# Gated linear and differential attention layers with adaptive RMS normalization

A Trainium2 kernel in Tile, and a series of changes to it. Each change is traced through the code, then its result is given.

The kernel runs `L` layers over units of 512 rows; six Python generators, interleaved by `run_streams` on a modelled clock and by `need`/`done` events, fix the order in which instructions are written. `prep_gen` normalizes and transposes a unit into `hhi` and `hlo`, `dense_gen` projects it with three-term F32R products, `gla_gen` runs the gated scan, and `qk_gen` with `attn_gen` does the differential attention. TensorE accumulates in the PSUM tags `acc`, `sc`, `tp` and `po`; VectorE and ScalarE evacuate them, GpSimd helps to combine in SBUF, and the sync queue moves weights, keys, values and rows. Semaphores are generated from the tile accesses. A tile waits for a slot of its tag, so slots cannot deadlock as long as everything a first write waits for stands earlier in code order.

## The inputs

The reference program's inputs, by name, type and shape:

~~~text
x: float32 [1, 2048, 1024]
c: float32 [1, 1024]
w_ada: float32 [2, 1024, 3072]
b_ada: float32 [2, 3072]
norm_g: float32 [2, 1024]
w_in: float32 [2, 1024, 3600]
conv_w: float32 [2, 4, 1024]
w_gk: float32 [2, 16, 256]
b_gk: float32 [2, 256]
gla_norm_g: float32 [2, 128]
qn_g: float32 [2, 64]
kn_g: float32 [2, 64]
lam_q1: float32 [2, 64]
lam_k1: float32 [2, 64]
lam_q2: float32 [2, 64]
lam_k2: float32 [2, 64]
diff_norm_g: float32 [2, 128]
w_out: float32 [2, 1024, 1024]
~~~

## The kernel

This version passes the check below.

~~~python
import math
from contextlib import ExitStack
import concourse.bass as bass
import concourse.tile as tile
from concourse import mybir
from concourse.masks import make_identity
from concourse._compat import with_exitstack
F32 = mybir.dt.float32
F32R = mybir.dt.float32r
BF16 = mybir.dt.bfloat16
AF = mybir.ActivationFunctionType
ALU = mybir.AluOpType
AX = mybir.AxisListType
PSUM = bass.MemoryType.PSUM
DRAM = bass.MemoryType.DRAM
P = 128
D = 1024
KT = D // P
UT = 512
TT = UT // P
CH = 64
EPS = 1e-6
NEG = -1e30
C_GQ, C_GV, C_GLR, C_GZ, C_D = 0, 512, 1024, 1040, 1552
@with_exitstack
def trunk_kernel(ctx, tc, x, c, w_ada, b_ada, norm_g, w_in, conv_w, w_gk, b_gk, gla_norm_g,
                 qn_g, kn_g, lam_q1, lam_k1, lam_q2, lam_k2, diff_norm_g, w_out, out):
    nc = tc.nc
    L = w_in.shape[0]
    S = x.shape[1]
    NU = S // UT
    xin, outf = x[0], out[0]
    pool = lambda name, bufs, **kw: ctx.enter_context(tc.tile_pool(name=name, bufs=bufs, **kw))
    cst = pool("cst", 1)
    p_h = pool("p_h", 1)
    p_x = pool("p_x", 1)
    p_t = pool("p_t", 6)
    p_raw = pool("p_raw", 4)
    p_w = pool("p_w", 3)
    p_oT = pool("p_oT", 8)
    p_s = pool("p_s", 4)
    p_at = pool("p_at", 2)
    p_kv = pool("p_kv", 5)
    p_q = pool("p_q", 4)
    p_o = pool("p_o", 1)
    p_z = pool("p_z", 3)
    p_sm = pool("p_sm", 4)
    ps_a = pool("ps_a", 4, space=PSUM)
    ps_s = pool("ps_s", 2, space=PSUM)
    ps_t = pool("ps_t", 1, space=PSUM)
    ps_o = pool("ps_o", 1, space=PSUM)
    dram = pool("dram", 1, space=DRAM)
    V, A, G, T = nc.vector, nc.scalar, nc.gpsimd, nc.tensor
    def acc():
        return ps_a.tile([P, 512], F32, tag="acc", name="acc")
    def sc():
        return ps_s.tile([P, 512], F32, tag="sc", name="sc")
    def tp():
        return ps_t.tile([P, 512], F32, tag="tp", name="tp")
    def po():
        return ps_o.tile([P, 512], F32, tag="po", name="po")
    def t2(shape=(P, 512), dt=F32):
        return p_t.tile(list(shape), dt, tag="t2", name="t2")
    ident = cst.tile([P, P], F32, name="ident")
    make_identity(nc, ident)
    ones = cst.tile([P, P], F32, name="ones")
    V.memset(ones, 1.0)
    mhalf = cst.tile([P, 16], F32, name="mhalf")
    V.memset(mhalf, -0.5)
    tri = cst.tile([P, P], F32, name="tri")
    G.memset(tri, 1.0 / 16.0)
    G.affine_select(out=tri, in_=tri, pattern=[[-1, P]], compare_op=ALU.is_gt, fill=0.0, base=0,
                    channel_multiplier=1)
    V.memset(tri[CH:P, 0:CH], 0.0)
    chk = cst.tile([P, 2], F32, name="chk")
    V.memset(chk, 0.0)
    V.memset(chk[0:CH, 0:1], 1.0 / 16.0)
    V.memset(chk[CH:P, 1:2], 1.0 / 16.0)
    mrow = cst.tile([1, P], BF16, name="mrow")
    V.memset(mrow, 0.0)
    V.memset(mrow[:, 0:CH], 1.0)
    mcol = cst.tile([1, CH], BF16, name="mcol")
    V.memset(mcol, NEG)
    R_C, R_N, R_B, R_CW = 0, 8, 8 + 8 * L, 8 + 24 * L
    R_GG, R_Q, R_K, R_DG = 8 + 56 * L, 8 + 57 * L, 8 + 58 * L, 8 + 59 * L
    NR = 8 + 60 * L
    rows = p_s.tile([P, P], F32, tag="s", name="rows")
    if NR < P:
        V.memset(rows, 0.0)
    nc.sync.dma_start(rows[R_C:R_C + 8, :], c.rearrange("o (k p) -> (o k) p", p=P))
    nc.sync.dma_start(rows[R_N:R_N + 8 * L, :], norm_g.rearrange("l (k p) -> (l k) p", p=P))
    for l in range(L):
        nc.sync.dma_start(rows[R_B + 16 * l:R_B + 16 * l + 16, :],
                          b_ada[l, 0:2 * D].rearrange("(k p) -> k p", p=P))
    nc.sync.dma_start(rows[R_CW:R_CW + 32 * L, :], conv_w.rearrange("l j (k p) -> (l j k) p", p=P))
    nc.sync.dma_start(rows[R_GG:R_GG + L, :], gla_norm_g)
    for half in range(2):
        nc.sync.dma_start(rows[R_Q:R_Q + L, half * 64:half * 64 + 64], qn_g)
        nc.sync.dma_start(rows[R_K:R_K + L, half * 64:half * 64 + 64], kn_g)
    nc.sync.dma_start(rows[R_DG:R_DG + L, :], diff_norm_g)
    vec = cst.tile([P, P], F32, name="vec")
    vps = tp()
    T.transpose(vps[:, 0:P], rows, ident)
    V.tensor_copy(vec, vps[:, 0:P])
    cact = cst.tile([P, KT], F32, name="cact")
    A.activation(cact, vec[:, R_C:R_C + KT], AF.Tanh, scale=0.5)
    V.scalar_tensor_tensor(cact, cact, 1.0, vec[:, R_C:R_C + KT], op0=ALU.add, op1=ALU.mult)
    V.tensor_scalar(cact, cact, 0.5, None, op0=ALU.mult)
    class Layer:
        pass
    layers = []
    for l in range(L):
        y = Layer()
        y.lam_init = 0.8 - 0.6 * math.exp(-0.3 * l)
        y.G = cst.tile([P, 1], F32, name=f"G{l}")
        V.scalar_tensor_tensor(y.G, vec[:, R_Q + l:R_Q + l + 1], 0.125, vec[:, R_K + l:R_K + l + 1],
                               op0=ALU.mult, op1=ALU.mult)
        y.gg = cst.tile([P, 1], F32, name=f"gg{l}")
        V.tensor_scalar(y.gg, vec[:, R_GG + l:R_GG + l + 1], 0.5, None, op0=ALU.mult)
        y.dg = cst.tile([P, 1], F32, name=f"dg{l}")
        V.tensor_scalar(y.dg, vec[:, R_DG + l:R_DG + l + 1], 0.5 * (1.0 - y.lam_init), None, op0=ALU.mult)
        y.cw = lambda j, ct, l=l: vec[:, R_CW + 32 * l + 8 * j + ct:R_CW + 32 * l + 8 * j + ct + 1]
        lm = t2((P, 4, 64))
        for i, v_ in enumerate((lam_q1, lam_k1, lam_q2, lam_k2)):
            nc.sync.dma_start(lm[:, i, :], v_[l:l + 1, :].broadcast_to([P, 64]))
        V.tensor_tensor(lm[:, 0, :], lm[:, 0, :], lm[:, 1, :], op=ALU.mult)
        V.tensor_tensor(lm[:, 1, :], lm[:, 2, :], lm[:, 3, :], op=ALU.mult)
        l2 = p_sm.tile([P, 2], F32, tag="l2", name="l2", bufs=1)
        V.tensor_reduce(l2, lm[:, 0:2, :], axis=AX.X, op=ALU.add)
        A.activation(l2, l2, AF.Exp)
        y.nlam = cst.tile([P, 1], F32, name=f"nlam{l}")
        V.tensor_tensor(y.nlam, l2[:, 1:2], l2[:, 0:1], op=ALU.subtract)
        V.tensor_scalar(y.nlam, y.nlam, y.lam_init, None, op0=ALU.subtract)
        layers.append(y)
    def gate_weights(l):
        y = layers[l]
        y.wgk = cst.tile([33, 256], F32, tag="wgk", name=f"wgk{l}")
        nc.sync.dma_start(y.wgk[0:16, :], w_gk[l])
        nc.sync.dma_start(y.wgk[16:32, :], w_gk[l])
        nc.sync.dma_start(y.wgk[32:33, :], b_gk[l:l + 1, :])
        y.wglr = cst.tile([P, KT, 32], F32R, tag="wglr", name=f"wglr{l}")
        gr = t2((P, KT, 16))
        nc.sync.dma_start(gr, w_in[l, :, C_GLR:C_GLR + 16].rearrange("(k p) n -> p k n", p=P))
        V.tensor_copy(y.wglr[:, :, 0:16], gr)
        V.tensor_tensor(y.wglr[:, :, 16:32], gr, y.wglr[:, :, 0:16].bitcast(F32), op=ALU.subtract)
    def ada_part(l, part, wait):
        y = layers[l]
        if part < 2:
            ps = None
        else:
            y.gate = cst.tile([P, D], F32, tag="gate", name=f"gate{l}")
            nc.sync.dma_start(y.gate, b_ada[l:l + 1, 2 * D:3 * D].broadcast_to([P, D]))
        sv = None
        for hf in range(2):
            am = p_x.tile([P, 512], F32, tag="am", name="am", bufs=1)
            for k in range(KT):
                wr = p_raw.tile([P, 512], F32, tag="raw", name="wr")
                nc.sync.dma_start(wr, w_ada[l, k * P:(k + 1) * P, part * D + hf * 512:part * D + hf * 512 + 512])
                if k == 0:
                    V.tensor_scalar(am, wr, cact[:, k:k + 1], None, op0=ALU.mult)
                else:
                    V.scalar_tensor_tensor(am, wr, cact[:, k:k + 1], am, op0=ALU.mult, op1=ALU.add)
                yield ("pe", 0, wait)
            ps = sc()
            if part < 2:
                for j in range(4):
                    T.matmul(ps[:, 2 * j:2 * j + 1], am[:, j * P:(j + 1) * P], ones[:, 0:1], start=True, stop=True)
                c0 = R_B + 16 * l + 8 * part + 4 * hf
                if hf == 0:
                    sv = cst.tile([P, KT], F32, name=f"mod{l}_{part}")
                V.tensor_tensor(sv[:, 4 * hf:4 * hf + 4], ps[:, 0:8].rearrange("p (k o) -> p k o", o=2)[:, :, 0],
                                vec[:, c0:c0 + 4], op=ALU.add)
            else:
                T.matmul(ps, ones, am, start=True, stop=True)
                sl = y.gate[:, hf * 512:hf * 512 + 512]
                V.tensor_tensor(sl, ps, sl, op=ALU.add)
            yield ("pe", 0.9, 1.0)
        if part == 0:
            y.B = sv
        elif part == 1:
            y.A = cst.tile([P, KT], F32, name=f"A{l}")
            V.scalar_tensor_tensor(y.A, sv, 1.0, vec[:, R_N + 8 * l:R_N + 8 * l + 8], op0=ALU.add, op1=ALU.mult)
        done("ada", l, part)
    def ada_first():
        y = layers[0]
        am = p_h.tile([P, 2 * D], F32, tag="hlo", name="am0")
        for k in range(KT):
            wr = p_s.tile([P, 2 * D], F32, tag="s", name="wr0")
            nc.sync.dma_start(wr, w_ada[0, k * P:(k + 1) * P, 0:2 * D])
            if k == 0:
                V.tensor_scalar(am, wr, cact[:, k:k + 1], None, op0=ALU.mult)
            else:
                V.scalar_tensor_tensor(am, wr, cact[:, k:k + 1], am, op0=ALU.mult, op1=ALU.add)
        ps = sc()
        for j in range(2 * KT):
            T.matmul(ps[:, 2 * j:2 * j + 1], am[:, j * P:(j + 1) * P], ones[:, 0:1], start=True, stop=True)
        sv = cst.tile([P, 2 * KT], F32, name="mod0")
        V.tensor_tensor(sv, ps[:, 0:4 * KT].rearrange("p (k o) -> p k o", o=2)[:, :, 0],
                        vec[:, R_B:R_B + 2 * KT], op=ALU.add)
        y.B = sv[:, 0:KT]
        y.A = cst.tile([P, KT], F32, name="A0")
        V.scalar_tensor_tensor(y.A, sv[:, KT:2 * KT], 1.0, vec[:, R_N:R_N + KT], op0=ALU.add, op1=ALU.mult)
        done("ada", 0, 1)
    state = {}
    events = {}
    clock = [0.0]
    def done(*ev):
        events[ev] = clock[0]
    def need(*ev, lag=0.0):
        return ("need", ev, lag)
    def pe(cost, wait=0.0):
        return ("pe", cost, wait)
    def run_streams(streams):
        st = [dict(g=g, ready=0.0, need=None) for g in streams]
        while st:
            for e in st:
                if e["need"] is not None:
                    ev, lag = e["need"]
                    if ev not in events or clock[0] < events[ev] + lag:
                        continue
                    e["need"] = None
                if e["ready"] > clock[0]:
                    continue
                try:
                    y = next(e["g"])
                except StopIteration:
                    st.remove(e)
                    break
                if y[0] == "need":
                    e["need"] = (y[1], y[2])
                else:
                    clock[0] += y[1]
                    e["ready"] = clock[0] + y[2]
                break
            else:
                nxt = []
                for e in st:
                    if e["need"] is not None:
                        ev, lag = e["need"]
                        if ev in events:
                            nxt.append(max(events[ev] + lag, e["ready"]))
                    else:
                        nxt.append(e["ready"])
                assert nxt, [e["need"] for e in st]
                clock[0] = max(min(nxt), clock[0]) + 1e-6
    def split_w(raw):
        hi = p_w.tile([P, 512], F32R, tag="whi", name="whi")
        lo = p_w.tile([P, 512], F32R, tag="wlo", name="wlo")
        A.copy(hi, raw)
        G.tensor_tensor(lo, raw, hi.bitcast(F32), op=ALU.subtract)
        return hi, lo
    def load_w(src, n=None):
        raw = p_raw.tile([P, 512], F32, tag="raw", name="raw")
        dst = raw if n is None else raw.rearrange("p (g n) -> p g n", n=n)
        nc.sync.dma_start(dst, src)
        return raw
    def silu2(dst, ps, shape=(P, 512)):
        th = t2(shape)
        A.activation(th, ps, AF.Tanh, scale=0.5)
        V.scalar_tensor_tensor(dst, th, 1.0, ps, op0=ALU.add, op1=ALU.mult)
    def prep_gen(l, u, xsrc):
        y = layers[l]
        key = l * NU + u
        for pr in range(TT // 2):
            xs = []
            xp = p_s.tile([P, 2, D], F32, tag="s", name="xp")
            nc.sync.dma_start(xp, xsrc(u)[pr * 256:pr * 256 + 256, :].rearrange("(i p) d -> p i d", p=P))
            for i in range(2):
                xt = xp[:, i, :]
                ss = p_sm.tile([P, 1], F32, tag="xss", name="xss")
                junk = t2((P, D), BF16)
                A.activation(junk, xt, AF.Square, accum_out=ss)
                V.tensor_scalar(ss, ss, 1.0 / D, EPS, op0=ALU.mult, op1=ALU.add)
                rs = p_sm.tile([P, 1], F32, tag="xrs", name="xrs")
                G.tensor_tensor(rs, ss, mhalf[:, 0:1], op=ALU.pow)
                V.tensor_scalar(xt, xt, rs, None, op0=ALU.mult)
                xs.append(xt)
            if pr == 0:
                yield need("free_h", key)
                yield need("ada", l, 1)
                state["hhi"] = p_h.tile([P, KT, UT], F32R, tag="hhi", name="hhi")
                state["hlo"] = p_h.tile([P, KT, UT], F32R, tag="hlo", name="hlo")
            else:
                yield pe(0, 8)
            hhi, hlo = state["hhi"], state["hlo"]
            for kk in range(KT // 2):
                ps = tp() if kk % 2 else sc()
                for j in range(2):
                    k = 2 * kk + j
                    for i in range(2):
                        T.transpose(ps[:, j * 256 + i * P:j * 256 + i * P + P], xs[i][:, k * P:(k + 1) * P], ident)
                hf = t2()
                for j in range(2):
                    k = 2 * kk + j
                    A.activation(hf[:, j * 256:j * 256 + 256], ps[:, j * 256:j * 256 + 256], AF.Identity,
                                 scale=y.A[:, k:k + 1], bias=y.B[:, k:k + 1])
                hi = hhi[:, 2 * kk:2 * kk + 2, pr * 256:pr * 256 + 256]
                lo = hlo[:, 2 * kk:2 * kk + 2, pr * 256:pr * 256 + 256]
                hv = hf.rearrange("p (j n) -> p j n", j=2)
                V.tensor_copy(hi, hv)
                V.tensor_tensor(lo, hv, hi.bitcast(F32), op=ALU.subtract)
                yield pe(0.44, 1.2)
        done("h", key)
    def proj_T(l, col, banks):
        hhi, hlo = state["hhi"], state["hlo"]
        for k in range(KT):
            hi, lo = split_w(load_w(w_in[l, k * P:(k + 1) * P, col:col + 512]))
            for j in range(4):
                cs = slice(j * P, (j + 1) * P)
                if k == 0:
                    banks.append(acc())
                T.matmul(banks[j], hi[:, cs], hhi[:, k, :], start=(k == 0), stop=False)
                T.matmul(banks[j], hi[:, cs], hlo[:, k, :], start=False, stop=False)
                T.matmul(banks[j], lo[:, cs], hhi[:, k, :], start=False, stop=(k == KT - 1))
                yield pe(0.65)
    def mm3(bank, ahi, alo, hi, lo, first, last):
        T.matmul(bank, ahi, hi, start=first, stop=False)
        T.matmul(bank, ahi, lo, start=False, stop=False)
        T.matmul(bank, alo, hi, start=False, stop=last)
    def proj_N(load, banks):
        hhi, hlo = state["hhi"], state["hlo"]
        for k in range(KT):
            hi, lo = split_w(load(k))
            for t in range(TT):
                ts_ = slice(t * P, (t + 1) * P)
                if k == 0:
                    banks.append(acc())
                mm3(banks[t], hhi[:, k, ts_], hlo[:, k, ts_], hi, lo, k == 0, k == KT - 1)
                yield pe(0.65)
    def to_oT(blocks, gain):
        ps = tp()
        for t in range(TT):
            T.transpose(ps[:, t * P:(t + 1) * P], blocks[t], ident)
        o2 = p_oT.tile([P, 2, UT], F32R, tag="oT", name="oT")
        A.activation(o2[:, 0, :], ps, AF.Copy, scale=gain)
        V.scalar_tensor_tensor(o2[:, 1, :], ps, gain, o2[:, 0, :].bitcast(F32), op0=ALU.mult, op1=ALU.subtract)
        return o2
    GL = {}
    def conv_evac(l, u, grp, banks):
        y = layers[l]
        halo = state["halo"]
        res = []
        for j in range(4):
            ct = 4 * grp + j
            ub = p_t.tile([P, UT + 4], F32, tag="ub", name="ub", bufs=2)
            V.tensor_copy(ub[:, 0:3], halo[:, ct, :])
            A.copy(ub[:, 3:3 + UT], banks[j])
            V.tensor_copy(halo[:, ct, :], ub[:, UT:UT + 3])
            cv = t2()
            V.tensor_scalar(cv, ub[:, 0:UT], y.cw(0, ct), None, op0=ALU.mult)
            for tap in range(1, 4):
                V.scalar_tensor_tensor(cv, ub[:, tap:tap + UT], y.cw(tap, ct), cv, op0=ALU.mult, op1=ALU.add)
            if ct < 2:
                dst = GL["qT"][:, ct, :]
            else:
                dst = p_q.tile([P, UT], F32, tag="qk", name="uT", bufs=4)
            silu2(dst, cv)
            res.append(dst)
        return res
    def gla_gen(l, u):
        y = layers[l]
        key = l * NU + u
        yield need("h", key, lag=2.0)
        if key:
            yield need("attn", key - 1, 3)
        hhi, hlo = state["hhi"], state["hlo"]
        if u == 0:
            state["halo"] = cst.tile([P, 8, 3], F32, tag="halo", name=f"halo{l}")
            V.memset(state["halo"], 0.0)
            s0 = p_sm.tile([P, 2, P], F32, tag="S", name="S", bufs=3)
            V.memset(s0, 0.0)
            state["S"] = s0
        gps = po()
        for k in range(KT):
            T.matmul(gps[0:32, :], y.wglr[:, k, :], hhi[:, k, :], start=(k == 0), stop=False)
            T.matmul(gps[0:32, :], y.wglr[:, k, :], hlo[:, k, :], start=False, stop=(k == KT - 1))
        gT = p_q.tile([33, 512], F32, tag="qk", name="gT", bufs=4)
        V.memset(gT[32:33, :], 1.0)
        V.tensor_copy(gT[0:32, :], gps[0:32, :])
        yield pe(3.5, 1.5)
        la = p_q.tile([P, TT, 256], F32, tag="q", name="la")
        for pr in range(2):
            yp = sc()
            for i in range(2):
                t = 2 * pr + i
                T.matmul(yp[:, i * 256:i * 256 + 256], gT[:, t * P:(t + 1) * P], y.wgk, start=True, stop=True)
            e1 = t2()
            A.activation(e1, yp, AF.Abs)
            A.activation(e1, e1, AF.Exp, scale=-1.0)
            A.activation(e1, e1, AF.Ln, bias=1.0)
            V.scalar_tensor_tensor(la[:, 2 * pr:2 * pr + 2, :].rearrange("p a n -> p (a n)"), yp, 0.0, e1,
                                   op0=ALU.min, op1=ALU.subtract)
        yield pe(1.8, 6.5)
        E = p_q.tile([P, TT, 256], F32, tag="q", name="E")
        for pr in range(2):
            bp = sc()
            for i in range(2):
                t = 2 * pr + i
                T.matmul(bp[:, i * 256:i * 256 + 256], tri, la[:, t, :], start=True, stop=True)
            A.activation(E[:, 2 * pr:2 * pr + 2, :].rearrange("p a n -> p (a n)"), bp, AF.Exp)
        yield pe(1.8)
        ap_ = tp()
        for pair in range(2):
            for t in range(TT):
                o_ = pair * 8 + 2 * t
                T.matmul(ap_[:, o_:o_ + 2], la[:, t, pair * P:pair * P + P], chk, start=True, stop=True)
        a_sb = p_sm.tile([P, 2, 8], F32, tag="a_sb", name="a_sb", bufs=2)
        A.activation(a_sb.rearrange("p a n -> p (a n)"), ap_[:, 0:16], AF.Exp)
        GL["qT"] = p_q.tile([P, 2, UT], F32, tag="q", name="qT")
        qT = GL["qT"]
        yield pe(1.8)
        done("gate", key)
        yield need("conv", key, 0, lag=8.0)
        cvs = GL["cv0"]
        vN = p_s.tile([P, TT, 512], F32, tag="s", name="vN")
        def tr(src):
            ps = tp()
            for t in range(TT):
                T.transpose(ps[:, t * P:(t + 1) * P], src[:, t * P:(t + 1) * P], ident)
            return ps.rearrange("p (t n) -> p t n", t=TT)
        for j in range(2):
            pv = tr(cvs[2 + j])
            ek = E[:, :, j * P:(j + 1) * P]
            V.tensor_tensor(ek, pv, ek, op=ALU.mult)
            yield pe(0.44, 3.0)
        done("ktr", key)
        yield need("conv", key, 1, lag=5.0)
        cvs = GL["cv1"]
        for j in range(4):
            pv = tr(cvs[j])
            A.copy(vN[:, :, j * P:(j + 1) * P], pv)
            yield pe(0.44, 3.0)
        done("vtr", key)
        Sp = state["S"]
        ss = p_sm.tile([P, TT, 4], F32, tag="gss", name="gss", bufs=2)
        wv = p_sm.tile([P, TT, 4], F32, tag="gw", name="gw", bufs=2)
        osb = p_o.tile([P, TT, 512], F32, tag="osb", name="osb")
        for t in range(TT):
            ops_ = [po(), tp()]
            for par in range(2):
                cidx = 2 * t + par
                rs = slice(par * CH, par * CH + CH)
                up = sc()
                for hd in range(4):
                    hs = slice((hd % 2) * 64, (hd % 2) * 64 + 64)
                    T.matmul(up[hs, (hd // 2) * P:(hd // 2) * P + P], E[rs, t, hd * 64:hd * 64 + 64],
                             vN[rs, t, hd * P:(hd + 1) * P], start=True, stop=True)
                Sn = p_sm.tile([P, 2, P], F32, tag="S", name="S", bufs=3)
                for pair in range(2):
                    V.scalar_tensor_tensor(Sn[:, pair, :], Sp[:, pair, :], a_sb[:, pair, cidx:cidx + 1],
                                           up[:, pair * P:pair * P + P], op0=ALU.mult, op1=ALU.add)
                Sp = Sn
                yield pe(0.87, 0.9)
                for hd in range(4):
                    hs = slice((hd % 2) * 64, (hd % 2) * 64 + 64)
                    T.matmul(ops_[hd % 2][rs, (hd // 2) * P:(hd // 2 + 1) * P],
                             qT[hs, hd // 2, cidx * CH:cidx * CH + CH], Sp[hs, hd // 2, :], start=True, stop=True)
                yield pe(0.87)
            sq = t2()
            for i in range(2):
                A.activation(sq[:, i * 256:i * 256 + 256], ops_[i][:, 0:256], AF.Square)
            V.tensor_reduce(ss[:, t, :], sq.rearrange("p (a n) -> p a n", a=4), axis=AX.X, op=ALU.add)
            V.tensor_scalar(ss[:, t, :], ss[:, t, :], 1.0 / P, 4096.0 * EPS, op0=ALU.mult, op1=ALU.add)
            G.tensor_tensor(wv[:, t, :], ss[:, t, :], mhalf[:, 0:4], op=ALU.pow)
            for i in range(2):
                V.tensor_tensor(osb[:, t, :].rearrange("p (a b n) -> p b a n", b=2, n=P)[:, i],
                                ops_[i][:, 0:256].rearrange("p (a n) -> p a n", n=P),
                                wv[:, t, 2 * i:2 * i + 2].unsqueeze(2).to_broadcast([P, 2, P]), op=ALU.mult)
            yield pe(0, 3.0)
        state["S"] = Sp
        GL["osb"] = osb
        done("scan", key)
        yield need("gz", key, lag=3.0)
        for hd in range(4):
            oTs[key, hd] = to_oT([osb[:, t, hd * P:(hd + 1) * P] for t in range(TT)], y.gg)
            yield pe(0.44, 1.5)
        done("oT", key, 0)
    KD = [[dram.tile([P, 2, UT], F32, name=f"kd{u}_{h}") for h in range(4)] for u in range(NU - 1)]
    VD = [[dram.tile([P, TT, P], F32, name=f"vd{u}_{h}") for h in range(4)] for u in range(NU - 1)]
    XD = [dram.tile([UT, D], F32, name=f"xd{u}") for u in range(NU)]
    oTs = {}
    HD = {}
    def head_evac(l, u, hd, banks):
        key = l * NU + u
        ss = p_sm.tile([P, TT, 4], F32, tag="qss", name="qss", bufs=2)
        rq = p_sm.tile([P, TT, 4], F32, tag="rq", name="rq", bufs=2)
        sz = p_z.tile([P, TT, P], F32, tag="z", name="z")
        Vt = p_kv.tile([P, TT, P], F32, tag="V", name="Vt")
        qk = []
        for t in range(TT):
            rw = t2((P, 256))
            A.copy(rw, banks[t][:, 0:256])
            silu2(sz[:, t, :], banks[t][:, 384:512], (P, P))
            V.tensor_copy(Vt[:, t, :], banks[t][:, 256:384])
            sq = t2((P, 256))
            A.activation(sq, rw, AF.Square)
            V.tensor_reduce(ss[:, t, :], sq.rearrange("p (a n) -> p a n", a=4), axis=AX.X, op=ALU.add)
            V.tensor_scalar(ss[:, t, :], ss[:, t, :], 1.0 / 64, EPS, op0=ALU.mult, op1=ALU.add)
            G.tensor_tensor(rq[:, t, :], ss[:, t, :], mhalf[:, 0:4], op=ALU.pow)
            n = p_q.tile([P, 4, 2, 64], F32, tag="qk", name="qk", bufs=4)
            V.tensor_tensor(n, rw.rearrange("p (a n) -> p a n", a=4).unsqueeze(2)
                            .to_broadcast([P, 4, 2, 64]),
                            rq[:, t, :].unsqueeze(2).unsqueeze(3).to_broadcast([P, 4, 2, 64]), op=ALU.mult)
            qk.append(n)
        HD[key, hd] = (qk, Vt, sz)
    def qk_gen(l, u, hd):
        y = layers[l]
        key = l * NU + u
        yield need("hev", key, hd, lag=6.0)
        qk, Vt, sz = HD.pop((key, hd))
        qh = p_q.tile([P, 2, UT], F32R, tag="q", name="qh")
        ql = p_q.tile([P, 2, UT], F32R, tag="q", name="ql")
        Kt = p_kv.tile([P, 2, UT], F32R, tag="K", name="Kt")
        for g in range(4):
            ps = tp()
            for t in range(TT):
                T.transpose(ps[:, t * P:(t + 1) * P], qk[t][:, g].rearrange("p a n -> p (a n)"), ident)
            if g < 2:
                A.activation(qh[:, g, :], ps, AF.Copy, scale=y.G)
                V.scalar_tensor_tensor(ql[:, g, :], ps, y.G, qh[:, g, :].bitcast(F32), op0=ALU.mult, op1=ALU.subtract)
            else:
                A.copy(Kt[:, g - 2, :], ps)
                V.tensor_tensor(Kt[64:128, g - 2, :], ps[64:128, :], Kt[64:128, g - 2, :].bitcast(F32), op=ALU.subtract)
            yield pe(0.44, 1.5)
        if u < NU - 1:
            nc.sync.dma_start(KD[u][hd], Kt.bitcast(F32))
            nc.sync.dma_start(VD[u][hd], Vt)
        HD[key, hd, "q"] = (qh, ql, Kt, Vt, sz)
        done("qkT", key, hd)
    def attn_gen(l, u, hd):
        y = layers[l]
        key = l * NU + u
        yield need("qkT", key, hd)
        qh, ql, Kt, Vt, sz = HD.pop((key, hd, "q"))
        Ks, Vs = [], []
        for j in range(u):
            a = p_kv.tile([P, 2, UT], F32R, tag="K", name="Kj")
            nc.sync.dma_start(a.bitcast(F32), KD[j][hd])
            b = p_kv.tile([P, TT, P], F32, tag="V", name="Vj")
            nc.sync.dma_start(b, VD[j][hd])
            Ks.append(a)
            Vs.append(b)
        Ks.append(Kt)
        Vs.append(Vt)
        ops_ = po()
        q_s, q_l, q_t = {}, {}, {}
        def scores(qt, m):
            nk = u * UT + (qt + 1) * P
            qs = slice(qt * P, qt * P + P)
            if m == 0:
                q_l[qt] = p_sm.tile([P, 2], F32, tag="ls", name="ls")
            ls = q_l[qt]
            s = p_s.tile([P, S], F32, tag="s", name="s")
            mx = p_sm.tile([P, 4], F32, tag="mx", name="mx")
            for j in range(u + 1):
                n = UT if j < u else (qt + 1) * P
                ps = sc()
                T.matmul(ps[:, 0:n], qh[:, m, qs], Ks[j][:, m, 0:n], start=True, stop=False)
                T.matmul(ps[:, 0:n], ql[:, m, qs], Ks[j][:, m, 0:n], start=False, stop=(j < u))
                if j == u:
                    T.matmul(ps[:, n - CH:n], mrow, mcol, start=False, stop=True)
                V.tensor_scalar(s[:, j * UT:j * UT + n], ps[:, 0:n], -1.0, None if j == 0 else mx[:, j - 1:j],
                                op0=ALU.mult, op1=ALU.min, accum_out=mx[:, j:j + 1])
                yield pe(max(n * 0.00085, 0.22), 0.2)
            A.activation(s[:, 0:nk], s[:, 0:nk], AF.Exp, scale=-1.0, bias=mx[:, u:u + 1],
                         accum_out=ls[:, m:m + 1])
            q_s[qt, m] = s
            if m == 1:
                r = p_sm.tile([P, 2], F32, tag="r", name="r")
                V.reciprocal(r[:, 0:1], ls[:, 1:2])
                V.scalar_tensor_tensor(r[:, 0:1], r[:, 0:1], y.nlam, ls[:, 0:1], op0=ALU.mult, op1=ALU.mult)
                V.scalar_tensor_tensor(r[:, 1:2], ls[:, 0:1], EPS, ls[:, 0:1], op0=ALU.mult, op1=ALU.mult)
                at, b = q_s.pop((qt, 0)), q_s.pop((qt, 1))
                for c0 in range(0, nk, 512):
                    c1 = min(nk, c0 + 512)
                    V.scalar_tensor_tensor(at[:, c0:c1], b[:, c0:c1], r[:, 0:1], at[:, c0:c1],
                                           op0=ALU.mult, op1=ALU.add)
                q_t[qt] = (at, r, clock[0] + 0.6 + 0.00083 * nk + 0.4 + 0.5 + 0.8)
        def pv(qt):
            at, r, t0 = q_t.pop(qt)
            nk = u * UT + (qt + 1) * P
            qs = slice(qt * P, qt * P + P)
            nb = nk // P
            o_ = ops_[:, qs]
            if t0 > clock[0]:
                yield pe(0, t0 - clock[0])
            prev = None
            def mmv(g0, w, aT):
                for i in range(w):
                    T.matmul(o_, aT[:, i * P:(i + 1) * P], Vs[g0 // 4][:, i, :],
                             start=(g0 + i == 0), stop=(g0 + i == nb - 1))
            for g0 in range(0, nb, 4):
                w = min(4, nb - g0)
                ps = tp()
                for i in range(w):
                    T.transpose(ps[:, i * P:(i + 1) * P], at[:, (g0 + i) * P:(g0 + i + 1) * P], ident)
                aT = p_at.tile([P, 512], F32, tag="aT", name="aT")
                A.copy(aT[:, 0:w * P], ps[:, 0:w * P])
                yield pe(0.11 * w, 0 if prev else 0.9)
                if prev:
                    mmv(*prev)
                    yield pe(0.22 * prev[1], 0.2)
                prev = (g0, w, aT)
            if nb > 4:
                yield pe(0, 0.7)
            mmv(*prev)
            yield pe(0.22 * prev[1])
            junk = t2((P, P))
            ss = p_sm.tile([P, 2], F32, tag="oss", name="oss")
            A.activation(junk, o_, AF.Square, accum_out=ss[:, 0:1])
            V.scalar_tensor_tensor(ss[:, 1:2], ss[:, 0:1], 1.0 / P, r[:, 1:2], op0=ALU.mult, op1=ALU.add)
            wq = p_sm.tile([P, 1], F32, tag="wq", name="wq")
            G.tensor_tensor(wq, ss[:, 1:2], mhalf[:, 0:1], op=ALU.pow)
            V.scalar_tensor_tensor(sz[:, qt, :], o_, wq, sz[:, qt, :], op0=ALU.mult, op1=ALU.mult)
        seq = [(qt, m) for qt in range(TT) for m in range(2)]
        order = [("s", 0), ("s", 1), ("s", 2), ("s", 3)]
        for qt in range(TT):
            order.append(("c", qt))
            for x_ in (2 * qt + 4, 2 * qt + 5):
                if x_ < 2 * TT:
                    order.append(("s", x_))
        for k_, i in order:
            if k_ == "s":
                yield from scores(*seq[i])
            else:
                yield from pv(i)
        yield pe(0, 3.5)
        oTs[key, 4 + hd] = to_oT([sz[:, t, :] for t in range(TT)], y.dg)
        yield pe(0.44)
        done("oT", key, 4 + hd)
        done("attn", key, hd)
    def src_in(u):
        return xin[u * UT:(u + 1) * UT, :]
    def src_d(u):
        return XD[u]
    def dst_out(u):
        return outf[u * UT:(u + 1) * UT, :]
    def io(l):
        return (src_in if l == 0 else src_d), (dst_out if l == L - 1 else src_d)
    def dense_gen(l, u):
        y = layers[l]
        key = l * NU + u
        yield need("h", key, lag=2.0)
        for grp in range(2):
            banks = []
            yield from proj_T(l, C_GQ + 512 * grp, banks)
            if grp == 0:
                yield need("gate", key)
            else:
                yield need("ktr", key)
            GL[f"cv{grp}"] = conv_evac(l, u, grp, banks)
            done("conv", key, grp)
        for hd in range(4):
            def ld(k, hd=hd):
                src = w_in[l, k * P:(k + 1) * P, C_D:C_D + 2048].rearrange("p (g n) -> p g n", n=512)
                return load_w(src[:, :, hd * P:hd * P + P], n=P)
            banks = []
            yield from proj_N(ld, banks)
            if hd == 0:
                yield need("vtr", key)
            else:
                yield need("qkT", key, hd - 1)
            if hd >= 2:
                yield need("attn", key, hd - 2)
            head_evac(l, u, hd, banks)
            done("hev", key, hd)
        banks = []
        yield from proj_N(lambda k: load_w(w_in[l, k * P:(k + 1) * P, C_GZ:C_GZ + 512]), banks)
        done("free_h", key + 1)
        osb = GL["osb"]
        for t in range(TT):
            sz = t2()
            silu2(sz, banks[t])
            G.tensor_tensor(osb[:, t, :], osb[:, t, :], sz, op=ALU.mult)
        done("gz", key)
        xsrc, xdst = io(l)
        for hf in range(2):
            cs = slice(hf * 512, hf * 512 + 512)
            banks = []
            for n_, k in enumerate((4, 5, 6, 0, 1, 2, 3, 7)):
                yield need("oT", key, 0 if k < 4 else k, lag=0.8)
                if n_ == 4:
                    rt = p_o.tile([P, TT, 512], F32, tag="osb", name="rt")
                    nc.sync.dma_start(rt, xsrc(u)[:, cs].rearrange("(t p) n -> p t n", p=P))
                raw = load_w(w_out[l, k * P:(k + 1) * P, cs])
                hi, lo = split_w(raw)
                oT = oTs[key, k]
                for t in range(TT):
                    ts_ = slice(t * P, (t + 1) * P)
                    if n_ == 0:
                        banks.append(acc())
                    mm3(banks[t], oT[:, 0, ts_], oT[:, 1, ts_], hi, lo, n_ == 0, n_ == KT - 1)
                    yield pe(0.65)
            yield need("ada", l, 2)
            xo = xdst(u)[:, cs].rearrange("(t p) n -> p t n", p=P)
            for t in range(TT):
                gy = t2()
                V.tensor_tensor(gy, banks[t], y.gate[:, cs], op=ALU.mult)
                G.tensor_tensor(rt[:, t, :], gy, rt[:, t, :], op=ALU.add)
                if t % 2:
                    nc.sync.dma_start(xo[:, t - 1:t + 1, :], rt[:, t - 1:t + 1, :])
        done("x", key)
    def chain(*gens):
        for g in gens:
            yield from g
    def attn_stream():
        for l in range(L):
            for u in range(NU):
                yield need("scan", l * NU + u)
                for hd in range(4):
                    yield from attn_gen(l, u, hd)
    def qk_stream():
        for l in range(L):
            for u in range(NU):
                yield need("scan", l * NU + u)
                for hd in range(4):
                    yield from qk_gen(l, u, hd)
    def gla_stream():
        for l in range(L):
            for u in range(NU):
                yield from gla_gen(l, u)
    def prep_stream():
        for l in range(L):
            for u in range(NU):
                if l > 0:
                    yield need("x", (l - 1) * NU + u)
                yield from pg if l == u == 0 else prep_gen(l, u, io(l)[0])
    def dense_stream():
        for l in range(L):
            for u in range(NU):
                yield from dense_gen(l, u)
    def ada_stream():
        yield need("h", 0)
        yield from ada_part(0, 2, 0.0)
        for l in range(1, L):
            yield need("h", (l - 1) * NU + max(NU - 3, 0))
            yield from ada_part(l, 0, 4.0)
            yield from ada_part(l, 1, 4.0)
            yield need("gate", l * NU - 1)
            gate_weights(l)
            yield need("x", l * NU - 1)
            yield from ada_part(l, 2, 1.0)
    done("free_h", 0)
    if True:
        gate_weights(0)
        pg = prep_gen(0, 0, src_in)
        next(pg)
        ada_first()
        run_streams([qk_stream(), attn_stream(), gla_stream(), prep_stream(), ada_stream(), dense_stream()])
_INS = ['x', 'c', 'w_ada', 'b_ada', 'norm_g', 'w_in', 'conv_w', 'w_gk', 'b_gk', 'gla_norm_g', 'qn_g', 'kn_g',
        'lam_q1', 'lam_k1', 'lam_q2', 'lam_k2', 'diff_norm_g', 'w_out']
def kernel(**inputs):
    import numpy as _np
    import concourse.bacc as _bacc
    import concourse.tile as _tile
    from concourse import mybir as _mybir
    from concourse.bass_utils import run_bass_kernel_spmd as _run
    nc = _bacc.Bacc("TRN2", target_bir_lowering=False, num_devices=1, dynamic_dma_scratch_size=1024)
    arrays, args = {}, []
    for name in _INS:
        a = _np.ascontiguousarray(inputs[name])
        arrays[f"in_{name}_dram"] = a
        args.append(nc.dram_tensor(f"in_{name}_dram", a.shape, _mybir.dt.from_np(a.dtype), kind="ExternalInput").ap())
    shape = inputs['x'].shape
    args.append(nc.dram_tensor("out_0_dram", shape, _mybir.dt.float32, kind="ExternalOutput").ap())
    with _tile.TileContext(nc) as tc:
        trunk_kernel(tc, *args)
    r = _run(nc, [arrays], core_ids=[0])
    return r.results[0]["out_0_dram"]
~~~

## The check

Each version is built for the chip and then run in the instruction-level simulator with its race detector on. The run must end, and the outputs must be finite and agree with the reference within bounds. A version can fail by a data race (a PSUM bank conflict among them), a semaphore race, a deadlock, NaN or inf, wrong values, a read of memory that it has not written, or a refusal by the build. The simulator fills memory that was never written with NaN and refuses most reads of bytes that still belong to an earlier tile. Tile gives a tile its slot at its first write; tiles of one tag take their slots in the order in which the code first writes them, while other ready work may be reordered; a deadlock over slots is found when the kernel is built.

## Change 1, to the kernel above

~~~diff
--- before.py
+++ after.py
@@ -331,9 +331,8 @@
         ps = tp()
         for t in range(TT):
             T.transpose(ps[:, t * P:(t + 1) * P], blocks[t], ident)
-        o2 = p_oT.tile([P, 2, UT], F32R, tag="oT", name="oT")
-        A.activation(o2[:, 0, :], ps, AF.Copy, scale=gain)
-        V.scalar_tensor_tensor(o2[:, 1, :], ps, gain, o2[:, 0, :].bitcast(F32), op0=ALU.mult, op1=ALU.subtract)
+        o2 = p_oT.tile([P, UT], F32, tag="oT", name="oT")
+        A.activation(o2, ps, AF.Copy, scale=gain)
         return o2
     GL = {}
     def conv_evac(l, u, grp, banks):
@@ -342,7 +341,7 @@
         res = []
         for j in range(4):
             ct = 4 * grp + j
-            ub = p_t.tile([P, UT + 4], F32, tag="ub", name="ub", bufs=2)
+            ub = p_t.tile([P, UT + 4], F32, tag="ub", name="ub", bufs=4)
             V.tensor_copy(ub[:, 0:3], halo[:, ct, :])
             A.copy(ub[:, 3:3 + UT], banks[j])
             V.tensor_copy(halo[:, ct, :], ub[:, UT:UT + 3])
@@ -488,11 +487,13 @@
         Vt = p_kv.tile([P, TT, P], F32, tag="V", name="Vt")
         qk = []
         for t in range(TT):
-            rw = t2((P, 256))
+            rw = p_t.tile([P, 256], F32, tag="rw", name="rw", bufs=4)
             A.copy(rw, banks[t][:, 0:256])
-            silu2(sz[:, t, :], banks[t][:, 384:512], (P, P))
+            th = p_t.tile([P, P], F32, tag="th", name="th", bufs=2)
+            A.activation(th, banks[t][:, 384:512], AF.Tanh, scale=0.5)
+            V.scalar_tensor_tensor(sz[:, t, :], th, 1.0, banks[t][:, 384:512], op0=ALU.add, op1=ALU.mult)
             V.tensor_copy(Vt[:, t, :], banks[t][:, 256:384])
-            sq = t2((P, 256))
+            sq = p_t.tile([P, 256], F32, tag="sq", name="sq", bufs=2)
             A.activation(sq, rw, AF.Square)
             V.tensor_reduce(ss[:, t, :], sq.rearrange("p (a n) -> p a n", a=4), axis=AX.X, op=ALU.add)
             V.tensor_scalar(ss[:, t, :], ss[:, t, :], 1.0 / 64, EPS, op0=ALU.mult, op1=ALU.add)
@@ -605,7 +606,7 @@
                 yield pe(0, 0.7)
             mmv(*prev)
             yield pe(0.22 * prev[1])
-            junk = t2((P, P))
+            junk = p_t.tile([P, P], F32, tag="th", name="junk", bufs=2)
             ss = p_sm.tile([P, 2], F32, tag="oss", name="oss")
             A.activation(junk, o_, AF.Square, accum_out=ss[:, 0:1])
             V.scalar_tensor_tensor(ss[:, 1:2], ss[:, 0:1], 1.0 / P, r[:, 1:2], op0=ALU.mult, op1=ALU.add)
@@ -684,12 +685,15 @@
                     nc.sync.dma_start(rt, xsrc(u)[:, cs].rearrange("(t p) n -> p t n", p=P))
                 raw = load_w(w_out[l, k * P:(k + 1) * P, cs])
                 hi, lo = split_w(raw)
-                oT = oTs[key, k]
+                oh = p_oT.tile([P, UT], F32R, tag="oh", name="oh", bufs=2)
+                ol = p_oT.tile([P, UT], F32R, tag="ol", name="ol", bufs=2)
+                A.copy(oh, oTs[key, k])
+                V.tensor_tensor(ol, oTs[key, k], oh.bitcast(F32), op=ALU.subtract)
                 for t in range(TT):
                     ts_ = slice(t * P, (t + 1) * P)
                     if n_ == 0:
                         banks.append(acc())
-                    mm3(banks[t], oT[:, 0, ts_], oT[:, 1, ts_], hi, lo, n_ == 0, n_ == KT - 1)
+                    mm3(banks[t], oh[:, ts_], ol[:, ts_], hi, lo, n_ == 0, n_ == KT - 1)
                     yield pe(0.65)
             yield need("ada", l, 2)
             xo = xdst(u)[:, cs].rearrange("(t p) n -> p t n", p=P)
@@ -731,6 +735,7 @@
                 yield from dense_gen(l, u)
     def ada_stream():
         yield need("h", 0)
+        yield need("conv", 0, 1)
         yield from ada_part(0, 2, 0.0)
         for l in range(1, L):
             yield need("h", (l - 1) * NU + max(NU - 3, 0))
~~~

The change stores each `oT` block as one F32 tile, splits it into `oh` and `ol` inside `dense_gen`, moves several scratch tiles to tags of their own, gives `ub` four slots, and delays the first gate computation. Two things are to be checked: whether all pools together fit the SBUF of a partition, and whether the two `th` slots shared by `head_evac` and `attn_gen` are released in code order.

`p_t` now holds six `t2` slots of 2 KiB, four `ub` of 2,080 bytes after padding, four `rw` of 1 KiB, two `th` of 512 bytes and two `sq` of 1 KiB: 27.125 KiB. `p_oT` holds eight `oT`, two `oh` and two `ol`, 24 KiB. With `L` at 2 and `S` up to 2048 the other pools take 171.56 KiB, `p_sm` included. The sum is 222.69 KiB. The Trainium skill's page "SBUF — State Buffer" gives 224 KiB per partition, and `dynamic_dma_scratch_size=1024` takes 1 KiB of it, so the pools fit.

In `head_evac`, `th` is written by `A.activation` and last read by the next instruction, which writes `sz[:, t, :]`. `sz` uses three `z` slots; the tile three heads back is last read in `to_oT`, which stands earlier through `need("attn", key, hd - 2)` for head 3 and `need("attn", key - 1, 3)` for the others. `junk` has a single accessor. Every `th` access therefore precedes the next `th` write in code. The event that the gate now waits for, `done("conv", 0, 1)`, comes before unit 0's `need("ada", l, 2)`.

Verdict: it passes the check.

Result: the version passed the check.

## Change 2, on top of change 1

~~~diff
--- before.py
+++ after.py
@@ -34,8 +34,8 @@
     cst = pool("cst", 1)
     p_h = pool("p_h", 1)
     p_x = pool("p_x", 1)
-    p_t = pool("p_t", 6)
-    p_raw = pool("p_raw", 4)
+    p_t = pool("p_t", 4)
+    p_raw = pool("p_raw", 5)
     p_w = pool("p_w", 3)
     p_oT = pool("p_oT", 8)
     p_s = pool("p_s", 4)
@@ -487,13 +487,11 @@
         Vt = p_kv.tile([P, TT, P], F32, tag="V", name="Vt")
         qk = []
         for t in range(TT):
-            rw = p_t.tile([P, 256], F32, tag="rw", name="rw", bufs=4)
+            rw = t2((P, 256))
             A.copy(rw, banks[t][:, 0:256])
-            th = p_t.tile([P, P], F32, tag="th", name="th", bufs=2)
-            A.activation(th, banks[t][:, 384:512], AF.Tanh, scale=0.5)
-            V.scalar_tensor_tensor(sz[:, t, :], th, 1.0, banks[t][:, 384:512], op0=ALU.add, op1=ALU.mult)
+            silu2(sz[:, t, :], banks[t][:, 384:512], (P, P))
             V.tensor_copy(Vt[:, t, :], banks[t][:, 256:384])
-            sq = p_t.tile([P, 256], F32, tag="sq", name="sq", bufs=2)
+            sq = t2((P, 256))
             A.activation(sq, rw, AF.Square)
             V.tensor_reduce(ss[:, t, :], sq.rearrange("p (a n) -> p a n", a=4), axis=AX.X, op=ALU.add)
             V.tensor_scalar(ss[:, t, :], ss[:, t, :], 1.0 / 64, EPS, op0=ALU.mult, op1=ALU.add)
~~~

The change cuts the default of `p_t` to four slots, raises `p_raw` to five, and returns `rw`, the tanh scratch and `sq` of `head_evac` to tag `t2`. Two things are to be checked: whether each `rw` can leave its `t2` slot once `n` obtains a `qk` slot, and whether `sq` in the scan obtains a `t2` slot while `ops_` holds its PSUM tiles.

Each iteration of `head_evac` writes three `t2` tiles in the order `rw`, tanh scratch, `sq`. `rw` is last read by the `V.tensor_tensor` that writes `n`, and the tile four places after it is the tanh scratch of the next iteration, behind that read. The four `n` fill the four `qk` slots. For head 0 those slots held `uT` tiles, transposed before `done("vtr", key)`; for later heads they held the preceding `n`, transposed before the preceding head's `done("qkT", key, hd)`. `dense_gen` waits for that event before calling `head_evac`, so `n` waits only on earlier code, and `rw` leaves.

In the scan, `sq` is written from `ops_` and consumed by `V.tensor_reduce` before the next yield. No `t2` tile is accessed across a yield, and at most two are alive together. While `ops_` holds `po` and `tp`, `qk_stream` and `attn_stream` wait for `scan`, and the next unit's transposes wait for `free_h`, which follows `qkT`. A `head_evac` falling in between uses neither PSUM tag, so `sq` gets its slot. The pools shrink by 8 KiB in all.

Verdict: it passes the check.

Result: the version passed the check.

## Change 3, to the kernel above

~~~diff
--- before.py
+++ after.py
@@ -284,7 +284,7 @@
                 yield pe(0, 8)
             hhi, hlo = state["hhi"], state["hlo"]
             for kk in range(KT // 2):
-                ps = tp() if kk % 2 else sc()
+                ps = tp()
                 for j in range(2):
                     k = 2 * kk + j
                     for i in range(2):
@@ -365,9 +365,10 @@
             yield need("attn", key - 1, 3)
         hhi, hlo = state["hhi"], state["hlo"]
         if u == 0:
+            gate_weights(l)
             state["halo"] = cst.tile([P, 8, 3], F32, tag="halo", name=f"halo{l}")
             V.memset(state["halo"], 0.0)
-            s0 = p_sm.tile([P, 2, P], F32, tag="S", name="S", bufs=3)
+            s0 = p_sm.tile([P, 2, P], F32, tag="S", name="S")
             V.memset(s0, 0.0)
             state["S"] = s0
         gps = po()
@@ -445,7 +446,7 @@
                     hs = slice((hd % 2) * 64, (hd % 2) * 64 + 64)
                     T.matmul(up[hs, (hd // 2) * P:(hd // 2) * P + P], E[rs, t, hd * 64:hd * 64 + 64],
                              vN[rs, t, hd * P:(hd + 1) * P], start=True, stop=True)
-                Sn = p_sm.tile([P, 2, P], F32, tag="S", name="S", bufs=3)
+                Sn = p_sm.tile([P, 2, P], F32, tag="S", name="S")
                 for pair in range(2):
                     V.scalar_tensor_tensor(Sn[:, pair, :], Sp[:, pair, :], a_sb[:, pair, cidx:cidx + 1],
                                            up[:, pair * P:pair * P + P], op0=ALU.mult, op1=ALU.add)
~~~

The change makes `prep_gen` transpose only into `tp()`, calls `gate_weights(l)` again at the start of each layer in `gla_gen`, and gives tag `S` the pool's four slots. Two things are to be checked: whether the second `wgk` and `wglr` tiles can take their single slots before any matmul reads them, and whether the one `tp` slot is always released for the next user.

The first `wgk` is accessed by three DMAs and the first `wglr` by two VectorE writes, the second of which also reads it. The matmuls on them stand in `gla_gen`, behind the repeated `gate_weights(l)`, which rebinds `y.wgk` and `y.wglr`. So the old tiles have no later accessor and their single slots come free before any matmul reads the new ones. For a later layer, `need("attn", key - 1, 3)` in `gla_gen` and `need("gate", l * NU - 1)` in `ada_stream` put the former layer's last gate matmuls earlier in code.

In `prep_gen` each `tp()` tile takes four transposes and is drained by two `A.activation` calls before `yield pe(0.44, 1.2)`. `qk_gen`, `pv` and `to_oT` also drain theirs before a yield. Only the scan's `ops_` keeps `tp` across yields. During it `qk_stream` and `attn_stream` wait for `scan`, and the next unit's `prep_gen` waits for `free_h`, which `dense_gen` raises only after `qkT` events that follow `scan`. The slot is always released by earlier code.

Both `S` calls take the default of four slots, 1 KiB more, for a total of 220.63 KiB.

Verdict: it passes the check.

Result: the version passed the check.

## Change 4, on top of change 1

~~~diff
--- before.py
+++ after.py
@@ -34,8 +34,8 @@
     cst = pool("cst", 1)
     p_h = pool("p_h", 1)
     p_x = pool("p_x", 1)
-    p_t = pool("p_t", 6)
-    p_raw = pool("p_raw", 4)
+    p_t = pool("p_t", 4)
+    p_raw = pool("p_raw", 5)
     p_w = pool("p_w", 3)
     p_oT = pool("p_oT", 8)
     p_s = pool("p_s", 4)
~~~

The change lowers the default slot count of `p_t` from six to four, which sets tag `t2`, and raises that of `p_raw` from four to five. Two things are to be checked: whether four `t2` slots serve the interleaved streams in code order without a cyclic wait, and whether the `raw` tiles of `ada_part` and `load_w` are released in order across five slots.

`t2` is used by `silu2`, `conv_evac`, `prep_gen`, the gate and scan parts of `gla_gen`, the tail of `dense_gen`, `gate_weights` and the setup code. `conv_evac` keeps `cv` and its `th` alive together, and the `gz` loop keeps `th` and `sz`; the other users need one tile at a time. `conv_evac` contains no yield, and `hf`, `e1`, scan `sq` and `gy` are all consumed before the next yield of their stream. So at most two `t2` tiles are open at any point of the code, and the tile four places later always stands behind the last access. The waits of those readers, such as `dst` for a `qk` slot after `need("ktr", key)`, also point to earlier code, so no circle forms.

A `wr` of `ada_part` is read by one VectorE instruction before the yield. A `raw` of `load_w` is read by `A.copy` and `G.tensor_tensor` in `split_w`, again before a yield; the `whi` and `wlo` it feeds are written by `dense_gen` alone, behind the previous pair's matmuls. Five slots are more than the one open tile needs. SBUF use falls by 2 KiB: minus 4 for `t2`, plus 2 for `raw`.

Verdict: it passes the check.

Result: the version passed the check.

## Change 5, on top of change 4

~~~diff
--- before.py
+++ after.py
@@ -341,7 +341,7 @@
         res = []
         for j in range(4):
             ct = 4 * grp + j
-            ub = p_t.tile([P, UT + 4], F32, tag="ub", name="ub", bufs=4)
+            ub = p_t.tile([P, UT + 4], F32, tag="ub", name="ub", bufs=2)
             V.tensor_copy(ub[:, 0:3], halo[:, ct, :])
             A.copy(ub[:, 3:3 + UT], banks[j])
             V.tensor_copy(halo[:, ct, :], ub[:, UT:UT + 3])
~~~

The change reduces the slots of tag `ub` in `conv_evac` from four to two. Two things are to be checked: whether every `ub` is released by its last tap and `halo` copy before the tile two iterations later is written, and whether `cv` and `th` can leave the four `t2` slots when `silu2` waits for a `qk` slot.

A `ub` is written by `V.tensor_copy(ub[:, 0:3], halo[:, ct, :])` and `A.copy(ub[:, 3:3 + UT], banks[j])`. Its readers are the copy back to `halo`, the `V.tensor_scalar` of tap 0 and three `V.scalar_tensor_tensor` taps, five in all and all in iteration `j`. Only `conv_evac` writes the tag, so the tile two iterations on is first written behind all five readers. Those readers need `banks[j]`, which the finished projection filled, and a `t2` slot for `cv`. Two slots suffice.

The `t2` order is `cv`, `th`, `cv`, `th`, so the tile four places later belongs to iteration `j + 2`. `cv` and `th` are last read by the `V.scalar_tensor_tensor` in `silu2` that writes `dst`. For group 0 the two `qk` tiles follow `need("gate", key)`, by which the matmuls on `gT` and the previous unit's `n` transposes are already written. For group 1 the four `qk` tiles follow `need("ktr", key)`, behind the transposes of the two group 0 tiles. For `ct` below 2 `dst` is `qT`, whose `q` slot was last read, if at all, by the previous unit's attention, which `need("attn", key - 1, 3)` in `gla_gen` puts earlier. `dst` thus waits only on earlier code, and both `t2` slots are released.

Verdict: it passes the check.

Result: the version passed the check.

## Change 6, to the kernel above

~~~diff
--- before.py
+++ after.py
@@ -605,7 +605,7 @@
                 yield pe(0, 0.7)
             mmv(*prev)
             yield pe(0.22 * prev[1])
-            junk = t2((P, P))
+            junk = p_t.tile([P, P], F32, tag="th", name="junk", bufs=2)
             ss = p_sm.tile([P, 2], F32, tag="oss", name="oss")
             A.activation(junk, o_, AF.Square, accum_out=ss[:, 0:1])
             V.scalar_tensor_tensor(ss[:, 1:2], ss[:, 0:1], 1.0 / P, r[:, 1:2], op0=ALU.mult, op1=ALU.add)
@@ -731,6 +731,7 @@
                 yield from dense_gen(l, u)
     def ada_stream():
         yield need("h", 0)
+        yield need("conv", 0, 1)
         yield from ada_part(0, 2, 0.0)
         for l in range(1, L):
             yield need("h", (l - 1) * NU + max(NU - 3, 0))
~~~

The change moves the `junk` tile of `attn_gen` from tag `t2` to a two-slot tag `th`, and makes `ada_stream` wait for the second convolution event before its first gate part. Two things are to be checked: whether the added `th` slots fit in SBUF beside the other pools, and whether `done("ada", 0, 2)` is reached without a cycle among the streams and their `raw` slots.

`junk` is `[P, P]` F32, 512 bytes, so two `th` slots add 1 KiB, while `t2` keeps six slots of 2 KiB. `p_t` becomes 12 + 4.0625 + 1 = 17.0625 KiB. With `L` at 2 and `S` up to 2048 all pools take 220.63 KiB per partition. The Trainium skill's page "SBUF — State Buffer" states 224 KiB, and `dynamic_dma_scratch_size=1024` takes 1 KiB, so the slots fit. Each `junk` has one accessor, the `A.activation` that writes it, and its slot is free once that ends.

`done("conv", 0, 1)` stands in `dense_gen` behind `h`, `gate` and `ktr` of unit 0. `gate` needs `h`, `ktr` needs `conv` of group 0, and `h` needs `ada` part 1, done before `run_streams` starts. None needs `("ada", 0, 2)`, which `dense_gen` requests only after the output products. `ada_part(0, 2, 0.0)` then yields only `pe` items. Each of its 16 `wr` tiles is read by one VectorE instruction before a yield, and each `load_w` tile is read by `split_w` likewise, so four `raw` slots are always released by earlier code and the event is reached.

Verdict: it passes the check.

Result: the version passed the check.

## Change 7, on top of change 4

~~~diff
--- before.py
+++ after.py
@@ -735,7 +735,6 @@
                 yield from dense_gen(l, u)
     def ada_stream():
         yield need("h", 0)
-        yield need("conv", 0, 1)
         yield from ada_part(0, 2, 0.0)
         for l in range(1, L):
             yield need("h", (l - 1) * NU + max(NU - 3, 0))
~~~

The change removes `need("conv", 0, 1)` from `ada_stream`, so that the first gate part may be issued as soon as the first `h` event is done. Two things are to be checked: whether `wr` and `load_w` tiles can share the five `raw` slots in their new code order, and whether the gate matmuls and `gla_gen` can share the `sc` and `t2` slots without a cyclic wait.

`ada_part(0, 2, 0.0)` writes eight `wr` tiles for each of two halves and yields after each; the VectorE instruction that folds `wr` into `am` stands before that yield. `dense_gen` calls `split_w(load_w(...))`, whose `A.copy` and `G.tensor_tensor` are likewise written before its next yield. However the two streams alternate, a `raw` tile has all its accessors in code before the next `raw` is first written, so five slots suffice. `am` has one slot: the second half's first write follows `T.matmul(ps, ones, am, start=True, stop=True)` of the first half.

The gate's `ps` takes an `sc` slot twice; each tile is written by one matmul and read by one `V.tensor_tensor` before the yield. In `gla_gen` the `yp`, `bp` and `up` tiles, and the `sc` tiles of `prep_gen` and `scores`, are also drained before a yield, so no `sc` tile stays open across streams and two slots serve all. `ada_part` takes no `t2` tile; `e1` and scan `sq` finish before a yield within the four slots. The stream's only remaining event here is `need("h", 0)`, raised by `prep_gen` without any gate event. No wait points forward in code.

Verdict: it passes the check.

Result: the version passed the check.
